# A change to a kernel

A Trainium2 kernel in Tile. Each change is traced through the code before it is run; then its result is given, and at the end why.

## The inputs

From the reference program:

~~~python
D_MODEL = 2048
BATCH = 1
SEQ = 256
DEPTH = 1
MLA_HEADS = 16
MLA_Q_RANK = 512
MLA_KV_RANK = 512
MLA_NOPE = 128
MLA_ROPE = 64
MLA_V = 128
MLA_QK_DIM = MLA_NOPE + MLA_ROPE
ROPE_THETA = 10000.0
FOX_HEADS = 16
FOX_HEAD_DIM = 128
FOX_FORGET_BIAS = 2.0
MLA_WIDTH = MLA_HEADS * MLA_V
FOX_WIDTH = FOX_HEADS * FOX_HEAD_DIM
MIX_WIDTH = MLA_WIDTH + FOX_WIDTH
Q_BLOCK = 128
PEER_HEADS = 8
PEER_QUERY_DIM = 256
PEER_HALF = PEER_QUERY_DIM // 2
PEER_N_KEYS = 128
PEER_N_EXPERTS = PEER_N_KEYS * PEER_N_KEYS
PEER_TOPK = 16
PEER_BLOCK = 128
NORM_EPS = 1e-6
IN_SPLIT_SIZES = (MLA_Q_RANK, MLA_KV_RANK, MLA_ROPE,
                  FOX_WIDTH, FOX_WIDTH, FOX_WIDTH, FOX_HEADS,
                  MLA_WIDTH, FOX_WIDTH)
IN_WIDTH = sum(IN_SPLIT_SIZES)
IN_SPLIT_POINTS = tuple(sum(IN_SPLIT_SIZES[:i + 1]) for i in range(len(IN_SPLIT_SIZES) - 1))
DEPTH_2 = 2
CHUNK = 64
LEFT_CHUNKS = 8
BAND = (LEFT_CHUNKS + 1) * CHUNK
MAX_REL = 128
N_MEM = 256
MIX_WIDTH_2 = D_MODEL
def setup_inputs(seed=0):
    out = dict(first_inputs(seed))
    for name, value in second_inputs(seed + 1).items():
        if name != "x":
            out[name + "_2"] = value
    return out
def setup_inputs(seed=0):
    import zlib
    import numpy as np
    out = dict(_drawn_inputs(seed))
    spreads = {}
    factors = {'mix_norm_g': 3.499,
     'b_gate': 6.941,
     'mla_q_latent_g': 7.222,
     'mla_kv_latent_g': 6.316,
     'mla_q_norm_g': 7.723,
     'mla_k_norm_g': 7.638,
     'fox_q_norm_g': 5.064,
     'fox_k_norm_g': 5.705,
     'mem_2': 7.218,
     'a_rel_bias_2': 8.0,
     'b_gate_w_2': 3.529,
     'b_gate_b_2': 8.0,
     'b_norm_g_2': 8.0,
     'w_mem_kv_2': 6.137}
    for name, (base, spread) in spreads.items():
        noise = np.random.default_rng([zlib.crc32(name.encode()), seed]).standard_normal(out[name].shape)
        drawn = base * np.exp(spread * noise) if base else spread * noise
        out[name] = __import__('jax').numpy.asarray(drawn.astype(out[name].dtype))
    for name, factor in factors.items():
        out[name] = (out[name] * factor).astype(out[name].dtype)
    return out
~~~

## The kernel

This version passes the check below. Parts that the changes do not touch are left out, as marked.

~~~python
import numpy as np
import concourse.bacc as _bacc
import concourse.bass as bass
import concourse.tile as tile
from concourse import bass_utils, mybir
from concourse._compat import with_exitstack
F = mybir.dt.float32
R = mybir.dt.float32r
B16 = mybir.dt.bfloat16
I32 = mybir.dt.int32
U32 = mybir.dt.uint32
AF = mybir.ActivationFunctionType
OP = mybir.AluOpType
AX = mybir.AxisListType
P = 128
D = 2048
KT = 16
NEG = -1.0e30
EPS = 1e-6
# ... lines 20 to 22 left out
SLOTS = {"b64": 24, "b512": 6, "k1": 6, "k2": 9, "k4": 21, "k16": 1}
SIZES = {"b64": 64, "b512": 512, "k1": 1024, "k2": 2048, "k4": 4096, "k16": 16384}
# ... lines 25 to 28 left out
def tile_kernel(ctx, tc, a, o):
# ... lines 30 to 36 left out
    V, S, G, PE = nc.vector, nc.scalar, nc.gpsimd, nc.tensor
    uid = [0]
    def new(shape, dt=F, cls=None):
        n = 4 if dt != B16 else 2
        for s in shape[1:]:
            n *= s
        if cls is None:
            cls = next(c for c in SIZES if SIZES[c] >= n)
        uid[0] += 1
        return ar.tile(list(shape), dt, tag=cls, bufs=SLOTS[cls], name=f"{cls}_{uid[0]}")
    def const(shape, name, dt=F):
        return cp.tile(list(shape), dt, tag=name, name=name)
    def psum(tag, shape=(P, 512), dt=F):
        uid[0] += 1
# ... lines 51 to 58 stand in the diff
            self.gen, self.done = gen, False
        def step(self):
            if not self.done:
                try:
                    next(self.gen)
                except StopIteration:
                    self.done = True
        def finish(self):
            while not self.done:
                self.step()
    def spawn(gen):
        t = Task(gen)
        tasks.append(t)
        return t
# ... lines 73 to 77 left out
    def later(n, fn):
        def gen():
            for _ in range(n):
                yield
            fn()
        return spawn(gen())
# ... lines 84 to 86 left out
    pos = [0]
# ... lines 88 to 97 left out
    def split(i):
        if i < len(srcs):
            _, kt, n = srcs[i]
            r = raws.pop(i)
            hi = wp.tile([P, kt, n], R, tag="whi", bufs=SPLIT_BUFS, name=f"whi{i}")
            lo = wp.tile([P, kt, n], R, tag="wlo", bufs=SPLIT_BUFS, name=f"wlo{i}")
            for k in parts(i, kt):
                S.copy(hi[:, k], r[:, k])
                V.tensor_sub(lo[:, k], r[:, k], hi[:, k].bitcast(F))
            splits[i] = (hi, lo)
    def nxt():
        i = pos[0]
        pos[0] += 1
        split(i + AHEAD)
        load_raw(i + AHEAD + RAW_BUFS)
        return splits.pop(i)
# ... lines 114 to 125 left out
    def sel(x, k):
        return x[k // 4][:, k % 4] if isinstance(x, list) else x[:, k]
    def chunk(src_list, xs, after, before=None, n=512):
        def fn():
            if before:
                before()
            xh, xl = xs()
            acc = [psum("acc") for _ in range(2)]
            k0, np_ = 0, len(src_list)
            for pi in range(np_):
                kt = src_list[pi][1]
                hi, lo = nxt()
                for k in range(kt):
                    for tt in range(2):
                        tk = slice(tt * P, tt * P + P)
                        mm3(acc[tt][:, :n], sel(xh, k0 + k)[:, tk], sel(xl, k0 + k)[:, tk], hi[:, k], lo[:, k],
                            pi == 0 and k == 0, pi == np_ - 1 and k == kt - 1)
                k0 += kt
                if pi == np_ - 1:
                    after(acc)
                tick()
        job(src_list, fn)
    def pieces(ap, n=512):
        return [(ap[i], 4, n) for i in range(ap.shape[0])]
    ident = const([P, P], "ident")
    identb = const([P, P], "identb", B16)
    maskb = const([P, P], "maskb", B16)
    nhalf = const([P, 16], "nhalf")
    def rstd(ss, n, inv, eps, scale=None):
        r = new([P, n])
        G.tensor_scalar(r, ss, inv, eps, op0=OP.mult, op1=OP.add)
        G.tensor_tensor(r, r, nhalf[:, :n], op=OP.pow)
        return r
    def transposes(ins, evac):
        for b0 in range(0, len(ins), 2):
            nb = min(2, len(ins) - b0)
            pt = psum("bt", (P, 2, 256))
            for b in range(nb):
                for tt in range(2):
                    PE.transpose(pt[:, b, tt * P:(tt + 1) * P], ins[b0 + b][tt], ident)
            evac(b0, nb, pt[:, :nb])
    def evac_split(hi, lo, gain=None):
        def f(b0, nb, pt):
            if gain is None:
                S.copy(hi[:, b0:b0 + nb], pt)
                V.tensor_sub(lo[:, b0:b0 + nb], pt, hi[:, b0:b0 + nb].bitcast(F))
            else:
                for b in range(nb):
                    g = gain[:, b0 + b:b0 + b + 1]
                    S.activation(hi[:, b0 + b], pt[:, b], AF.Copy, scale=g)
# ... lines 176 to 178 left out
    def square_sums(dst, src, scale):
        junk = new([P, src.shape[2]], cls="b512" if src.shape[2] <= 128 else "k2")
        for j in range(src.shape[1]):
            S.activation(junk, src[:, j], AF.Square, scale=scale, accum_out=dst[:, j:j + 1])
    def heads4(ap):
        return ap.rearrange("p (h d) -> p h d", h=4)
    def bcast(r, n):
        return r.unsqueeze(2).to_broadcast([P, r.shape[1], n])
    def log_sigmoid(x, n, parts=P):
        t, u, w = (new([parts, n]) for _ in range(3))
        V.tensor_scalar(t, x, -1.0, None, op0=OP.mult)
        V.tensor_tensor(t, t, x, op=OP.min)
# ... lines 191 to 193 left out
        V.tensor_scalar(u, t, 1.0, None, op0=OP.add)
        V.tensor_scalar(w, u, -1.0, None, op0=OP.add)
# ... lines 196 to 202 left out
        V.tensor_scalar(x, x, 0.0, None, op0=OP.min)
        V.tensor_sub(x, x, t)
    def causal_heads(parts, extra, bias, vt, y):
        prob, probT, rs = {}, {}, {}
        def scores(h):
            pp = parts(h)
            sc = psum("bs", (P, 3, P))
            for q1 in range(2):
                out = sc[:, 1:3].rearrange("p a b -> p (a b)") if q1 else sc[:, 0]
                n = 256 if q1 else P
                for i, (qT, kT) in enumerate(pp):
                    PE.matmul(out, qT[:, q1 * P:(q1 + 1) * P], kT[:, :n], start=i == 0,
                              stop=extra is None and i == len(pp) - 1)
                if extra is not None:
                    extra(h, out, sc[:, 2 if q1 else 0], n)
            src = sc
            if bias is not None:
                src = new([P, 3, P], cls="k2")
                b = bias(h)
                V.tensor_tensor(src[:, 1:3], sc[:, 1:3], b, op=OP.add)
                V.tensor_tensor(src[:, 0], sc[:, 0], b[:, 1], op=OP.add)
            m = new([P, 4])
            pr = new([P, 3, P], cls="k2")
            V.tensor_reduce(m[:, 0:1], src[:, 0], axis=AX.X, op=OP.max, negate=True)
            V.tensor_reduce(m[:, 1:2], src[:, 1:3], axis=AX.XY, op=OP.max, negate=True)
            S.activation(pr[:, 0], src[:, 0], AF.Exp, bias=m[:, 0:1], accum_out=m[:, 2:3])
            S.activation(pr[:, 1:3], src[:, 1:3], AF.Exp, bias=m[:, 1:2], accum_out=m[:, 3:4])
# ... lines 230 to 232 left out
        def trans(h):
            pr = prob.pop(h)
            pt = psum("bt", (P, 3, P))
            for i in range(3):
                PE.transpose(pt[:, i], pr[:, i], ident)
            t = new([P, 3, P], cls="k2")
            V.tensor_copy(t, pt)
            probT[h] = t
        def values(h):
            t, r = probT.pop(h), rs.pop(h)
# ... lines 243 to 246 left out
            for tt in range(2):
                S.activation(y[:, tt, h], py[:, tt], AF.Copy, scale=r[:, tt:tt + 1])
        for s in range(6):
            if s >= 2:
                values(s - 2)
            if 1 <= s <= 4:
                trans(s - 1)
            if s < 4:
                scores(s)
            yield
# ... lines 257 to 262 stand in the diff
            xh, xl = new([P, 4, 256], R), new([P, 4, 256], R)
            for k in parts(i, 4):
                load(xr[:, k], a["xT"][:, 4 * i:4 * i + 4][:, k])
                if i == 0 and k.start == 0:
                    load(gm, a["g_mix"])
                    load_raw(0)
            if i:
                load_raw(i)
            for j in range(4):
                g = gm[:, 4 * i + j:4 * i + j + 1]
                S.activation(xh[:, j], xr[:, j], AF.Copy, scale=g)
                V.scalar_tensor_tensor(xl[:, j], xr[:, j], g, xh[:, j].bitcast(F), op0=OP.mult, op1=OP.subtract)
            st["x"][0].append(xh)
            st["x"][1].append(xl)
            if i < AHEAD:
# ... lines 278 to 295 stand in the diff
            yield
# ... lines 297 to 335 stand in the diff
        rest = 2 * PI
        for bits in (7, 11, 15, None):
            c = rest if bits is None else np.floor(rest * 2.0 ** bits) / 2.0 ** bits
            rest -= c
            V.scalar_tensor_tensor(ang, k, -float(c), ang, op0=OP.mult, op1=OP.add)
        V.tensor_scalar(ang, ang, 3.1415925, -3.1415925, op0=OP.min, op1=OP.max)
        sn, cs = new([P, 2, 32]), new([P, 2, 32])
        yield
        S.activation(sn, ang, AF.Sin)
        S.activation(t, ang, AF.Sin, scale=0.5)
        yield
# ... lines 347 to 354 stand in the diff
                    V.scalar_tensor_tensor(tb[:, tt, i], g[:, half * 32:half * 32 + 32], scale, tr[:, tt],
                                           op0=OP.mult, op1=OP.mult)
            st["rope_" + nm] = tb
    def rope(dst, src, tb, tt, nh):
        def t(i):
            return tb[:, tt, i].unsqueeze(1).to_broadcast([P, nh, 32])
        x1, x2, o1, o2 = src[:, :, 0:32], src[:, :, 32:64], dst[:, :, 0:32], dst[:, :, 32:64]
        t1 = new([P, nh, 32])
        t2 = new([P, nh, 32])
        G.tensor_tensor(t1, x1, t(0), op=OP.mult)
        G.tensor_tensor(t2, x2, t(1), op=OP.mult)
        G.tensor_tensor(o1, t1, t2, op=OP.subtract)
        t1 = new([P, nh, 32])
        t2 = new([P, nh, 32])
# ... lines 369 to 406 stand in the diff
        ssk = const([P, 2], "kpe_ss")
        lf = new([P, 2, 16])
        bf = st["b_forget"]
        for tt in range(2):
            r = st["rx"][:, tt:tt + 1]
            V.tensor_scalar(kp[:, tt, 0], acc[tt][:, 0:64], r, None, op0=OP.mult)
            V.scalar_tensor_tensor(lf[:, tt], acc[tt][:, 64:80], r, bf, op0=OP.mult, op1=OP.add)
        cum = const([16, 256], "cum")
        st["kr"], st["ssk"], st["cum"] = kr, ssk, cum
        def gen():
            yield
            for tt in range(2):
                square_sums(ssk[:, tt:tt + 1], kp[:, tt], 1.0)
                rope(kr[:, tt], kp[:, tt], st["rope_k"], tt, 1)
            yield from log_sigmoid(lf.rearrange("p a b -> p (a b)"), 32)
            yield
            pc = psum("bs", (16, 2, P))
            PE.matmul(pc[:, 0], lf[:, 0], st["tri"], start=True, stop=True)
            PE.matmul(pc[:, 1], lf[:, 0], st["ones"], start=True, stop=False)
            PE.matmul(pc[:, 1], lf[:, 1], st["tri"], start=False, stop=True)
            S.activation(cum, pc.rearrange("p a b -> p (a b)"), AF.Copy, scale=-1.0)
        spawn(gen())
    yd = dp.tile([8, P, 2, 512], F, name="yd")
    def store_y(i, y):
        later(2, lambda: load(yd[i], y.rearrange("p a h d -> p a (h d)")))
    def norm_heads(acc, ss0, inv, key, gain, extra_scale=None, rope_src=None):
        outT = new([P, 4, 256])
        st[key] = outT
        ropeT = None
# ... lines 436 to 463 stand in the diff
                    S.copy(outT[:, b0:b0 + nb], pt)
                else:
                    S.activation(outT[:, b0:b0 + nb], pt, AF.Copy, scale=gain)
            transposes([[tok[:, tt, h] for tt in range(2)] for h in range(4)], ev)
            if rope_src is not None:
                yield
                transposes([[rt[:, tt, 2 * b:2 * b + 2].rearrange("p a b -> p (a b)") for tt in range(2)]
                            for b in range(2)], lambda b0, nb, pt: V.tensor_copy(ropeT[:, b0:b0 + nb], pt))
        return spawn(gen())
    att_queue = []
    def att_runner():
        while True:
# ... lines 476 to 478 left out
            for _ in att_queue.pop(0):
                yield
    def fox(g):
        def q_after(acc):
            st["fq_task"] = norm_heads(acc, None, 1.0 / P, ("fqT", g)[0] + str(g), st["gq_fox"], st["rx"])
        def k_after(acc):
            st["fk_task"] = norm_heads(acc, None, 1.0 / P, "fkT" + str(g), None, st["rx"])
        def v_after(acc):
            vt = new([P, 2, 4, P])
            for tt in range(2):
                S.activation(vt[:, tt].rearrange("p h d -> p (h d)"), acc[tt], AF.Copy, scale=st["rx"][:, tt:tt + 1])
            def gen():
                qT, kT = st.pop("fqT" + str(g)), st.pop("fkT" + str(g))
                for t in (st["fq_task"], st["fk_task"]):
                    while not t.done:
                        yield
                y = new([P, 2, 4, P])
                def extra(h, out, diag, n):
                    PE.matmul(out, ident[:16, 4 * g + h:4 * g + h + 1].to_broadcast([16, P]), st["cum"][:, :n], start=False, stop=False)
                    PE.matmul(diag, identb, maskb, start=False, stop=True)
                yield from causal_heads(lambda h: [(qT[:, h], kT[:, h])], extra, None, vt, y)
                store_y(4 + g, y)
# ... lines 501 to 505 left out
            return spawn(wait())
        return q_after, k_after, v_after
    def q_rope_after(j):
        def after(acc):
# ... lines 510 to 513 left out
            for tt in range(2):
                S.copy(raw[:, tt].rearrange("p h d -> p (h d)"), acc[tt])
            def gen():
                for tt in range(2):
                    t = new([P, 8, 64])
                    G.tensor_tensor(t, raw[:, tt], raw[:, tt], op=OP.mult)
                    V.tensor_reduce(sq[:, tt], t, axis=AX.X, op=OP.add)
                    rope(rot[:, tt], raw[:, tt], st["rope_q"], tt, 8)
                yield
            spawn(gen())
        return after
    def mla(g):
        def q_after(acc):
            j, h0 = g // 2, 4 * (g % 2)
            rot, sq = st["qrot", j], st["qss", j]
            st["mq", g] = norm_heads(acc, lambda tt: sq[:, tt, h0:h0 + 4], 1.0 / 192, "mqT%d" % g, st["gq_mla"],
                                     None, lambda tt: rot[:, tt, h0:h0 + 4])
        def k_after(acc):
            st["mk", g] = norm_heads(acc, lambda tt: st["ssk"][:, tt:tt + 1].to_broadcast([P, 4]), 1.0 / 192,
                                     "mkT%d" % g, None, None,
                                     lambda tt: st["kr"][:, tt].to_broadcast([P, 4, 64]))
        def v_after(acc):
            vt = new([P, 2, 4, P])
            for tt in range(2):
                S.copy(vt[:, tt].rearrange("p h d -> p (h d)"), acc[tt])
            qT, qr, kT, kr = (st.pop(n % g) for n in ("mqT%d", "mqT%d_r", "mkT%d", "mkT%d_r"))
            tq, tk = st["mq", g], st["mk", g]
            def gen():
                while not (tq.done and tk.done):
                    yield
                y = new([P, 2, 4, P])
                def parts(h):
                    pr = slice(64 * (h % 2), 64 * (h % 2) + 64)
                    return [(qT[:, h], kT[:, h]), (qr[pr, h // 2], kr[pr, h // 2])]
                def extra(h, out, diag, n):
                    PE.matmul(diag, identb, maskb, start=False, stop=True)
                yield from causal_heads(parts, extra, None, vt, y)
                store_y(g, y)
            st["att", g] = spawn(gen())
        return q_after, k_after, v_after
# ... lines 554 to 563 stand in the diff
    def mla_job(g, j):
        cq, ckv = lambda: st["cq"], lambda: st["ckv"]
        if j == 0:
            chunk(pieces(a["wq_up"][g // 2:g // 2 + 1]), cq, q_rope_after(g // 2))
        elif j == 1:
            chunk(pieces(a["wq_up"][2 + g:3 + g]), cq, mla(g)[0])
        else:
            w = a["wkv_up"]
            i = g if j == 2 else 4 + g
            chunk(pieces(w[i:i + 1]), ckv, mla(g)[j - 1])
    def gate(c):
        def before():
            bg = new([P, 512])
            load(bg, row(a["b_gate"], 512, off=512 * c))
# ... lines 578 to 580 left out
        def after(acc):
            bg, y = st.pop(("gin", c))
# ... lines 583 to 585 left out
            for tt in range(2):
                V.scalar_tensor_tensor(z[:, tt], acc[tt], st["rx"][:, tt:tt + 1], bg, op0=OP.mult, op1=OP.add)
            def gen():
                S.activation(z, z, AF.Sigmoid)
                G.tensor_tensor(z, z, y, op=OP.mult)
                yield
                yield
                transposes([[z[:, tt, b * P:(b + 1) * P] for tt in range(2)] for b in range(4)],
                           evac_split(hi, lo))
            st["mT_task", c] = spawn(gen())
        chunk(pieces(w1[13 + c]), xs, after, before=before)
    def wout(kg, first=False, last=False):
        for n in range(4):
            def fn(n=n):
                if first and n == 0:
                    xa = new([P, 2, D], cls="k16")
# ... lines 602 to 604 left out
                for j in range(2):
# ... lines 606 to 614 left out
                    if j == 1:
                        xa = st["xa"]
                        for tt in range(2):
                            xc = xa[:, tt, n * 512:(n + 1) * 512]
                            V.tensor_tensor(xc, acc[tt], xc, op=OP.add)
# ... lines 620 to 623 left out
    def x_ready(n):
        if n == 0:
            st["x_ss"] = new([P, 2, 4])
            st["h2"] = ([], [])
            gf = const([P, KT], "g_ffn")
# ... lines 629 to 633 left out
        def gen():
            yield
            junk = new([P, 512])
            for tt in range(2):
                S.activation(junk, xa[:, tt, n * 512:(n + 1) * 512], AF.Square, accum_out=st["x_ss"][:, tt, n:n + 1])
            transposes([[xa[:, tt, (4 * n + b) * P:(4 * n + b + 1) * P] for tt in range(2)] for b in range(4)],
                       evac_split(hi, lo, st["g_ffn"][:, 4 * n:4 * n + 4]))
            if n == 3:
                ss = new([P, 2])
                V.tensor_reduce(ss, st["x_ss"], axis=AX.X, op=OP.add)
                r = rstd(ss, 2, 1.0 / D, EPS)
                rh = const([P, 2], "rh")
                G.tensor_copy(rh, r)
                st["rh"] = rh
                load(xd, xa)
            yield
        st["xr", n] = spawn(gen())
# ... lines 651 to 653 left out
    for g in range(1, 4):
        for j in range(3):
            mla_job(*small.pop(0))
            fox_job(g, j)
    for c in range(4, 8):
        mla_job(*small.pop(0))
        gate(c)
    mla_job(*small.pop(0))
# ... lines 662 to 671 left out
    xd = dp.tile([P, 2, D], F, name="xd")
    slot = {}
    def peer_start():
# ... lines 675 to 677 left out
        io = const([P, P], "iota")
        load(io, row(a["c_iota"], P))
        st["sk"], st["iota"] = sk, io
        for nm in ("s", "i"):
            slot[nm] = new([P, 2, KT, 16], cls="k2")
        t = new([P, 3, 2, P])
        for i, nm in enumerate(("i1", "i2", "gt")):
            slot[nm] = t[:, i]
    def peer_q(c):
        def after(acc):
            tok = new([P, 2, 512])
            for tt in range(2):
                S.activation(tok[:, tt], acc[tt], AF.Copy, scale=st["rh"][:, tt:tt + 1])
            qT = new([P, 4, 256])
            def gen():
                yield
                transposes([[tok[:, tt, b * P:(b + 1) * P] for tt in range(2)] for b in range(4)],
                           lambda b0, nb, pt: S.copy(qT[:, b0:b0 + nb], pt))
                yield
                scs = []
                for tt in range(2):
                    p4 = psum("bs", (P, 4, P))
                    for b in range(4):
                        PE.matmul(p4[:, b], qT[:, b, tt * P:(tt + 1) * P], st["sk"][c // 2][:, 4 * (c % 2) + b],
                                  start=True, stop=True)
                    sc = new([P, 4, P])
                    S.copy(sc, p4)
                    scs.append(sc)
                yield
                for tt in range(2):
                    for b in range(4):
                        top16(slot["s"][:, tt, 4 * c + b], slot["i"][:, tt, 4 * c + b], scs[tt][:, b], P)
                        if b % 2:
                            yield
            st["pq", c] = spawn(gen())
        chunk(pieces(a["w_peer_q"][c]), lambda: st["h2"], after, before=peer_start if c == 0 else None)
    def top16(val, idx, src, n):
        iu = new([P, 16], U32)
        rest = new([P, n])
        V.max(val[:, 0:8], src)
        V.max_index(iu[:, 0:8], val[:, 0:8], src)
        V.match_replace(rest, val[:, 0:8], src, -3.0e38)
# ... lines 720 to 722 left out
    def route():
# ... lines 724 to 729 left out
        for tt in range(2):
            s, ix = slot["s"][:, tt], slot["i"][:, tt]
            ts, tp = new([P, 8, 16]), new([P, 8, 16])
            for h in range(8):
                cand = new([P, 16, 16])
                V.tensor_tensor(cand, s[:, 2 * h].unsqueeze(2).to_broadcast([P, 16, 16]),
                                s[:, 2 * h + 1].unsqueeze(1).to_broadcast([P, 16, 16]), op=OP.add)
# ... lines 737 to 739 left out
            V.tensor_scalar(hi, tp, 1.0 / 16, -0.46875, op0=OP.mult, op1=OP.add)
            V.tensor_scalar(hi, hi, 12582912.0, None, op0=OP.add)
            V.tensor_scalar(hi, hi, 12582912.0, None, op0=OP.subtract)
            V.scalar_tensor_tensor(lo, hi, -16.0, tp, op0=OP.mult, op1=OP.add)
            i16 = st["iota"][:, :16]
            for which, sel, nm in ((0, hi, "i1"), (1, lo, "i2")):
                for h0 in range(0, 8, 2):
                    eq = new([P, 2, 16, 16], cls="k2")
                    V.tensor_tensor(eq, sel[:, h0:h0 + 2].unsqueeze(3).to_broadcast([P, 2, 16, 16]),
                                    i16.unsqueeze(1).unsqueeze(1).to_broadcast([P, 2, 16, 16]), op=OP.is_equal)
                    src = ix.rearrange("p (h c) k -> p h c k", c=2)[:, h0:h0 + 2, which]
                    G.tensor_tensor(eq, eq, src.unsqueeze(2).to_broadcast([P, 2, 16, 16]), op=OP.mult)
                    V.tensor_reduce(slot[nm][:, tt, 16 * h0:16 * h0 + 32].rearrange("p (h k) -> p h k", h=2), eq,
                                    axis=AX.X, op=OP.add)
# ... lines 754 to 756 left out
            V.tensor_tensor(ts, ts, nm8.unsqueeze(2).to_broadcast([P, 8, 16]), op=OP.add)
            S.activation(ts, ts, AF.Exp)
            V.tensor_reduce(sm, ts, axis=AX.X, op=OP.add)
            V.reciprocal(sm, sm)
            V.tensor_tensor(slot["gt"][:, tt].rearrange("p (h k) -> p h k", h=8), ts,
                            sm.unsqueeze(2).to_broadcast([P, 8, 16]), op=OP.mult)
            yield
            pt = psum("bt", (P, 3, P))
            for i, nm in enumerate(("i1", "i2", "gt")):
                PE.transpose(pt[:, i], slot[nm][:, tt], ident)
# ... lines 767 to 769 left out
            S.copy(ghT[:, tk], pt[:, 2])
            V.tensor_sub(glT[:, tk], pt[:, 2], ghT[:, tk].bitcast(F))
            yield
            for tb in range(4 * tt, 4 * tt + 4):
                stage = new([P, P, 32])
                ohs = None
                for t0 in list(range(32 * tb, 32 * tb + 32, 4)) + [None]:
                    prev, ohs = ohs, None
                    if t0 is not None:
                        ohs = (t0, *(new([P, 4, P], R) for _ in range(3)))
                        io = st["iota"]
                        for j in range(4):
                            t = t0 + j
                            G.tensor_scalar(ohs[1][:, j], io, sT["i1"][:, t:t + 1], None, op0=OP.is_equal)
                            for dst, g in ((ohs[2], ghT.bitcast(F)), (ohs[3], glT)):
                                V.tensor_scalar(dst[:, j], io, sT["i2"][:, t:t + 1], g[:, t:t + 1],
                                                op0=OP.is_equal, op1=OP.mult)
                    if prev is not None:
# ... lines 788 to 793 left out
                        S.copy(stage[:, :, q:q + 4], pg.rearrange("p j i -> p i j"))
                    if t0 is not None:
# ... lines 796 to 798 left out
    def expert_u(c):
        def after(acc):
            tok = new([P, 2, 512])
            for tt in range(2):
                V.tensor_scalar(tok[:, tt], acc[tt], st["rh"][:, tt:tt + 1], None, op0=OP.mult)
            aT = new([P, 4, 256])
            def gen():
                yield
                transposes([[tok[:, tt, b * P:(b + 1) * P] for tt in range(2)] for b in range(4)],
                           lambda b0, nb, pt: S.activation(aT[:, b0:b0 + nb], pt, AF.Gelu))
                yield
                yield
                load(ad[c], aT.rearrange("p a b -> p (a b)"))
            st["u", c] = spawn(gen())
        def before():
# ... lines 814 to 819 left out
        chunk(pieces(a["peer_u"][c]), lambda: st["h2"], after, before=before)
# ... lines 821 to 826 left out
    def gate_mul(c):
        at, gt = st.pop(("vin", c))
# ... lines 829 to 831 left out
        S.copy(hi, at)
        V.tensor_sub(lo, at, hi.bitcast(F))
        st["w", c] = (hi, lo)
    def expert_v(c0, last):
        for n in range(4):
            def fn(n=n):
                if n == 0 and c0 == 0:
                    st["xa"] = new([P, 2, D], cls="k16")
                    load(st["xa"], xd)
                if n == 0 and not last:
                    gate_in(c0 + 2)
                    gate_in(c0 + 3)
                if n in (2, 3) and not last:
                    gate_mul(c0 + n)
                acc = [psum("acc") for _ in range(2)]
                for j in range(2):
                    wh, wl = st["w", c0 + j]
# ... lines 849 to 854 left out
                    if j == 1:
                        xa = st["xa"]
                        for tt in range(2):
                            xc = xa[:, tt, n * 512:(n + 1) * 512]
                            V.tensor_tensor(xc, acc[tt], xc, op=OP.add)
# ... lines 860 to 865 left out
            job([(a["peer_v"][c0 + j, n], 4, 512) for j in range(2)], fn)
    def mem_tile(j):
# ... lines 868 to 872 left out
        S.copy(hi, raw)
        G.tensor_tensor(lo, raw, hi.bitcast(F), op=OP.subtract)
        st["mem"][0].append(hi)
        st["mem"][1].append(lo)
    def x2_ready(n, plain=True):
# ... lines 878 to 882 left out
        def gen():
            yield
            transposes([[xa[:, tt, (4 * n + b) * P:(4 * n + b + 1) * P] for tt in range(2)] for b in range(4)],
                       evac_split(hi, lo))
            yield
        return spawn(gen())
    def to_heads(key, scale):
        def after(acc):
            tok = new([P, 2, 512])
            outT = new([P, 4, 256])
            st[key] = outT
            for tt in range(2):
                S.activation(tok[:, tt], acc[tt], AF.Copy, scale=scale)
            def gen():
                yield
                transposes([[tok[:, tt, b * P:(b + 1) * P] for tt in range(2)] for b in range(4)],
                           lambda b0, nb, pt: V.tensor_copy(outT[:, b0:b0 + nb], pt))
            st[key + "_task"] = spawn(gen())
        return after
    def to_tokens(key):
        def after(acc):
            vt = new([P, 2, 4, P])
            st[key] = vt
            for tt in range(2):
                S.copy(vt[:, tt].rearrange("p h d -> p (h d)"), acc[tt])
        return after
    def mem_kv(l):
        chunk(pieces(a["w_mem_kv"][l, 0]), lambda: st["mem"], to_heads("memk", 1.0))
        chunk(pieces(a["w_mem_kv"][l, 1]), lambda: st["mem"], to_tokens("memv"))
    def gate_logits(l):
        def after(acc):
            tok = new([P, 2, 16])
            for tt in range(2):
                S.copy(tok[:, tt], acc[tt])
# ... lines 917 to 920 left out
            load(gb, row(a["gate_b"], 256, off=256 * l))
            def gen():
                yield
                pt = psum("bt", (16, 2, P))
                for tt in range(2):
                    PE.transpose(pt[:, tt], tok[:, tt], ident)
                lrT = new([16, 2, P])
                V.tensor_copy(lrT, pt)
                yield
                pl = psum("bs", (P, 2, 256))
                for tt in range(2):
                    PE.matmul(pl[:, tt], lrT[:, tt], gw, start=True, stop=True)
                V.tensor_tensor(lg, pl, gb.unsqueeze(1).to_broadcast([P, 2, 256]), op=OP.add)
                f = lg.rearrange("p a b -> p (a b)")
                yield from log_sigmoid(f, 512)
                V.tensor_scalar(f, f, 1.0 / 16, None, op0=OP.mult)
            st["lg_task"] = spawn(gen())
        return after
    def gla(l):
# ... lines 940 to 943 left out
        def gen():
            while not (tq.done and tl.done):
                yield
            ws = new([P, 4, 8, P], cls="k16")
# ... lines 948 to 953 left out
            load(gg, row(a["b_norm_g"], P, off=P * l))
            ss = new([P, 2, 4])
            yield
            for hp in range(2):
                kx = new([P, P])
                for tt in range(2):
# ... lines 960 to 970 left out
                    V.tensor_tensor(qf, f, q.unsqueeze(1).to_broadcast([P, 8, P]), op=OP.mult)
                    V.tensor_tensor(f, f, k.unsqueeze(1).to_broadcast([P, 8, P]), op=OP.mult)
                    if tt == 0:
                        G.tensor_copy(kx, f[:, 7])
                    yield
                    for e in range(2):
# ... lines 977 to 986 left out
                        V.tensor_reduce(at, prod.rearrange("p l i -> p i l"), axis=AX.X, op=OP.add)
                        if tt:
# ... lines 989 to 991 left out
                            S.copy(ax, px)
# ... lines 993 to 997 left out
                        S.copy(y[:, tt, h], po)
                        S.activation(at, po, AF.Square, accum_out=ss[:, tt, h:h + 1])
            r = rstd(ss.rearrange("p a b -> p (a b)"), 8, 1.0 / P, EPS)
            for tt in range(2):
                V.tensor_tensor(y[:, tt], y[:, tt], bcast(r[:, 4 * tt:4 * tt + 4], P), op=OP.mult)
                G.tensor_tensor(y[:, tt], y[:, tt], gg.unsqueeze(1).to_broadcast([P, 4, P]), op=OP.mult)
        st["y_task", 2] = spawn(gen())
    def band(l, g):
# ... lines 1006 to 1009 left out
        def gen():
            while not (tq.done and tk.done):
                yield
            bs = new([P, 4, 2, P])
            load(bs, a["a_bias"][l, :, 4 * g:4 * g + 4])
            yield from causal_heads(lambda h: [(qT[:, h], kT[:, h])], None, lambda h: bs[:, h], vt, y)
        st["y_task", g] = spawn(gen())
    def memory(l):
# ... lines 1018 to 1021 left out
        def gen():
            while not (tq.done and tk.done):
                yield
            pend = {}
            for s in range(6):
                if s >= 2:
                    h = s - 2
                    pT, r = pend.pop(("t", h))
                    py = psum("bs", (P, 2, P))
                    for tt in range(2):
                        for m in range(2):
                            PE.matmul(py[:, tt], pT[:, 2 * tt + m], vt[:, m, h], start=m == 0, stop=m == 1)
                    for tt in range(2):
                        S.activation(y[:, tt, h], py[:, tt], AF.Copy, scale=r[:, tt:tt + 1])
                if 1 <= s <= 4:
                    h = s - 1
                    pr, r = pend.pop(("p", h))
                    pt = psum("bt", (P, 4, P))
                    for i in range(4):
                        PE.transpose(pt[:, i], pr[:, i // 2, (i % 2) * P:(i % 2) * P + P], ident)
                    pT = new([P, 4, P])
                    V.tensor_copy(pT, pt)
                    pend["t", h] = (pT, r)
                if s < 4:
                    h = s
                    sc = psum("bs", (P, 2, 256))
                    for tt in range(2):
                        PE.matmul(sc[:, tt], qT[:, h, tt * P:tt * P + P], kT[:, h], start=True, stop=True)
                    m, r = new([P, 4]), new([P, 2])
                    V.tensor_reduce(m[:, 0:2], sc, axis=AX.X, op=OP.max, negate=True)
                    pr = new([P, 2, 256])
                    for tt in range(2):
                        S.activation(pr[:, tt], sc[:, tt], AF.Exp, bias=m[:, tt:tt + 1], accum_out=m[:, 2 + tt:3 + tt])
                    V.reciprocal(r, m[:, 2:4])
                    pend["p", h] = (pr, r)
                yield
# ... lines 1058 to 1071 left out
            def gen():
                yield
                transposes([[z[:, tt, b * P:(b + 1) * P] for tt in range(2)] for b in range(4)], evac_split(hi, lo))
# ... lines 1075 to 1082 left out
        def gen():
            xa, mv = st["xa"], st["stats"]
            ag, nb = new([P, 2, 2]), new([P, 2])
            for tt in range(2):
                V.bn_aggr(ag[:, tt], mv[:, tt])
            r = rstd(ag[:, :, 1], 2, 1.0, LN_EPS)
            V.scalar_tensor_tensor(nb, ag[:, :, 0], -1.0, r, op0=OP.mult, op1=OP.mult)
            for n in range(4):
                gb = st.pop(("gb", n))
                for tt in range(2):
                    xc = xa[:, tt, n * 512:(n + 1) * 512]
                    S.activation(xc, xc, AF.Identity, scale=r[:, tt:tt + 1], bias=nb[:, tt:tt + 1])
                    V.tensor_tensor(xc, xc, gb[:, 0], op=OP.mult)
                    V.tensor_tensor(xc, xc, gb[:, 1], op=OP.add)
                    if l == 1:
                        load(o[:, tt, n * 512:(n + 1) * 512], xc)
                if l == 0:
                    yield
                    x2_ready(n)
            if l == 0:
                yield
                load(xd, xa)
# ... lines 1105 to 1134 left out
    def layer(l):
# ... lines 1136 to 1143 left out
        def to_pairs(acc, b, scale):
            tok, outT = new([P, 2, 256]), st["bqk"]
            for tt in range(2):
                S.activation(tok[:, tt], acc[tt][:, 0:256], AF.Copy, scale=scale)
            def gen():
                yield
                transposes([[tok[:, tt, i * P:(i + 1) * P] for tt in range(2)] for i in range(2)],
                           lambda b0, nb, pt: V.tensor_copy(outT[:, b + b0:b + b0 + nb], pt))
# ... lines 1152 to 1185 left out
    for c0 in range(0, 32, 2):
# ... lines 1187 to 1190 left out
def prep(inp):
# ... lines 1192 to 1208 left out
    d["w1"] = tiles(w[:, np.concatenate(cols)])
# ... lines 1210 to 1219 left out
    gq, gk = f("mla_q_norm_g")[0], f("mla_k_norm_g")[0]
# ... lines 1221 to 1234 left out
    half = lambda m: ca(m.reshape(2, 4, 4, 128, -1).transpose(0, 1, 3, 2, 4))
# ... lines 1236 to 1275 left out
~~~

## The check

Each version is built for the chip and then run in the instruction-level simulator with its race detector on. The run must end, and the outputs must be finite and agree with the reference within bounds. A version can fail by a data race, a semaphore race, a deadlock, NaN or inf, wrong values, a read of memory that it has not written, or a refusal by the build. The simulator fills memory that was never written with NaN and refuses most reads of bytes that still belong to an earlier tile. Tile gives a tile its slot at its first write; tiles of one tag take their slots in the order in which the code first writes them, while other ready work may be reordered; a deadlock over slots is found when the kernel is built.

## Change 1, to the kernel above

~~~diff
--- before.py
+++ after.py
@@ -51,8 +51,8 @@
         return ps.tile(list(shape), dt, tag=tag, bufs=4 if tag == "acc" else 2, name=f"{tag}_{uid[0]}")
     def row(ap, n, off=0, parts=P):
         return bass.AP(tensor=ap.tensor, offset=off, ap=[[0, parts], [1, n]])
-    def load(dst, src):
-        nc.sync.dma_start(dst, src)
+    def load(dst, src, q=None):
+        (q or nc.sync).dma_start(dst, src)
     tasks = []
     class Task:
         def __init__(self, gen):
@@ -257,6 +257,7 @@
     st = {}
     def start():
         gm = const([P, KT], "g_mix")
+        V.memset(nhalf, -0.5)
         st["x"] = ([], [])
         for i in range(4):
             xr = new([P, 4, 256])
@@ -278,18 +279,34 @@
                 split(i)
         load_raw(4)
     def start2():
+        q = nc.gpsimd
+        xt = new([P, 2, D], cls="k16")
+        st["xt0"] = xt
+        for nm, shape in (("g_lat", [P, 8]), ("g_heads", [P, 8])):
+            st[nm] = const(shape, nm)
+            load(st[nm], a[nm], q)
+        load(ident, a["c_ident"], q)
+        tmp = new([P, 192])
+        st["pos"], st["freq"] = new([P, 2], I32), tmp[:, 160:192]
+        load(st["pos"], a["positions"], q)
+        load(st["freq"], row(a["c_freq"], 32), q)
+        for i, nm in enumerate(("q", "k")):
+            st["g_rope_" + nm] = tmp[:, 64 * i:64 * i + 64]
+            load(st["g_rope_" + nm], row(a["g_rope_" + nm], 64), q)
+        st["b_forget"] = const([P, 16], "b_forget")
+        load(st["b_forget"], row(a["b_forget"], 16), q)
+        st["causal"] = new([P, P])
+        load(st["causal"], a["c_causal"], q)
+        st["tri"], st["ones"] = const([P, P], "tri"), const([P, P], "ones")
+        load(st["tri"], a["c_tri"], q)
         spawn(start2_gen())
     def start2_gen():
-        load(ident, a["c_ident"])
-        V.memset(nhalf, -0.5)
-        V.tensor_copy(identb, ident)
-        xt = new([P, 2, D], cls="k16")
-        ss = new([P, 2])
+        xt = st["xt0"]
+        rx = const([P, 2], "rx")
+        st["rx"] = rx
+        ss, part = new([P, 2]), new([P, 2, 4])
         for tt in range(2):
             load(xt[:, tt], a["x"][:, tt])
-        part = new([P, 2, 4])
-        rx = const([P, 2], "rx")
-        st["rx"] = rx
         yield
         for tt in range(2):
             square_sums(part[:, tt], heads4(xt[:, tt]), 1.0)
@@ -297,39 +314,23 @@
         V.tensor_reduce(ss, part, axis=AX.X, op=OP.add)
         r = rstd(ss, 2, 1.0 / D, EPS)
         G.tensor_copy(rx, r)
-        mk = new([P, P])
-        load(mk, a["c_causal"])
-        V.tensor_copy(maskb, mk)
-        gk = const([P, 8], "g_heads")
-        load(gk, a["g_heads"])
+        V.memset(st["ones"], 1.0)
+        V.tensor_copy(identb, ident)
+        V.tensor_copy(maskb, st.pop("causal"))
+        gk = st["g_heads"]
         st["gq_mla"], st["gq_fox"] = const([P, 1], "gq_mla"), const([P, 1], "gq_fox")
-        V.tensor_mul(st["gq_mla"], gk[:, 0:1], gk[:, 1:2])
-        V.tensor_scalar(st["gq_mla"], st["gq_mla"], 192.0 ** -0.5, None, op0=OP.mult)
-        V.tensor_mul(st["gq_fox"], gk[:, 2:3], gk[:, 3:4])
-        V.tensor_scalar(st["gq_fox"], st["gq_fox"], 128.0 ** -0.5, None, op0=OP.mult)
-        gl = const([P, 8], "g_lat")
-        load(gl, a["g_lat"])
-        st["g_lat"] = gl
-        tri = const([P, P], "tri")
-        load(tri, a["c_tri"])
-        ones = const([P, P], "ones")
-        V.memset(ones, 1.0)
-        bf = const([P, 16], "b_forget")
-        load(bf, row(a["b_forget"], 16))
-        st["b_forget"] = bf
-        st["tri"], st["ones"] = tri, ones
-        st["xt0"] = xt
+        for nm, i, d in (("gq_mla", 0, 192.0), ("gq_fox", 2, 128.0)):
+            V.tensor_mul(st[nm], gk[:, i:i + 1], gk[:, i + 1:i + 2])
+            V.tensor_scalar(st[nm], st[nm], d ** -0.5, None, op0=OP.mult)
     def rope_tables():
         spawn(rope_tables_gen())
     def rope_tables_gen():
-        pi = new([P, 2], I32)
-        load(pi, a["positions"])
-        pf, fr = new([P, 2]), new([P, 32])
-        V.tensor_copy(pf, pi)
-        load(fr, row(a["c_freq"], 32))
+        pf, fr = new([P, 2]), st["freq"]
+        V.tensor_copy(pf, st["pos"])
         ang, k, t = new([P, 2, 32]), new([P, 2, 32]), new([P, 2, 32])
         for tt in range(2):
             V.tensor_scalar(ang[:, tt], fr, pf[:, tt:tt + 1], None, op0=OP.mult)
+        yield
         magic = 12582912.0
         V.tensor_scalar(k, ang, 0.5 / PI, magic, op0=OP.mult, op1=OP.add)
         V.tensor_scalar(k, k, magic, None, op0=OP.subtract)
@@ -347,8 +348,7 @@
         V.tensor_mul(cs, t, t)
         V.tensor_scalar(cs, cs, -2.0, 1.0, op0=OP.mult, op1=OP.add)
         for nm, scale in (("q", 192.0 ** -0.5), ("k", 1.0)):
-            g = new([P, 64])
-            load(g, row(a["g_rope_" + nm], 64))
+            g = st["g_rope_" + nm]
             tb = const([P, 2, 4, 32], "rope_" + nm)
             for tt in range(2):
                 for i, (half, tr) in enumerate(((0, cs), (1, sn), (0, sn), (1, cs))):
@@ -369,38 +369,36 @@
         G.tensor_tensor(t1, x1, t(2), op=OP.mult)
         G.tensor_tensor(t2, x2, t(3), op=OP.mult)
         G.tensor_tensor(o2, t1, t2, op=OP.add)
-    def latent(which):
+    def latent_cols(which, c0, c1):
         def after(acc):
-            ss, part = new([P, 2]), new([P, 2, 2])
+            if c0 == 0:
+                st[which + "_tok"] = new([P, 2, 512])
+            tok = st[which + "_tok"]
+            for tt in range(2):
+                S.activation(tok[:, tt, c0:c1], acc[tt][:, 0:c1 - c0], AF.Copy, scale=st["rx"][:, tt:tt + 1])
+            if c1 < 512:
+                return
             if "lat" not in st:
                 st["lat"] = new([P, 2, 2, 4, 256], R, cls="k16")
             hi, lo = (st["lat"][:, which == "ckv", i] for i in range(2))
             st[which] = (hi, lo)
-            halves = [t if isinstance(t, tuple) else (t[:, 0:256], t[:, 256:512]) for t in acc]
             def gen():
+                ss = new([P, 2])
+                yield
+                square_sums(ss, tok, 1.0)
+                r = rstd(ss, 2, 1.0 / 512, EPS)
+                yield
                 for tt in range(2):
-                    for i, t in enumerate(halves[tt]):
-                        square_sums(part[:, tt, i:i + 1], t.unsqueeze(1), st["rx"][:, tt:tt + 1])
-                V.tensor_reduce(ss, part, axis=AX.X, op=OP.add)
-                r = rstd(ss, 2, 1.0 / 512, EPS)
-                G.tensor_mul(r, r, st["rx"])
-                yield
-                tok = new([P, 2, 512])
-                for tt in range(2):
-                    n = 0
-                    for t in halves[tt]:
-                        w = t.shape[1]
-                        V.tensor_scalar(tok[:, tt, n:n + w], t, r[:, tt:tt + 1], None, op0=OP.mult)
-                        n += w
+                    V.tensor_scalar(tok[:, tt], tok[:, tt], r[:, tt:tt + 1], None, op0=OP.mult)
                 yield
                 g = st["g_lat"][:, 0:4] if which == "cq" else st["g_lat"][:, 4:8]
                 transposes([[tok[:, tt, b * P:(b + 1) * P] for tt in range(2)] for b in range(4)],
                            evac_split(hi, lo, g))
-            st[which + "_task"] = spawn(gen())
+            spawn(gen())
         return after
     def kv_after(acc):
+        latent_cols("ckv", 296, 512)(acc)
         kpe_after([t[:, 216:296] for t in acc])
-        latent("ckv")([(half["a"][tt][:, 0:296], acc[tt][:, 0:216]) for tt in range(2)])
     def kpe_after(acc):
         kp = const([P, 2, 1, 64], "kpe")
         kr = const([P, 2, 1, 64], "kpe_rot")
@@ -436,28 +434,28 @@
         if rope_src is not None:
             ropeT = new([P, 2, 256])
             st[key + "_r"] = ropeT
+        tok = new([P, 2, 4, P])
+        for tt in range(2):
+            f = tok[:, tt].rearrange("p h d -> p (h d)")
+            if extra_scale is None:
+                S.copy(f, acc[tt])
+            else:
+                S.activation(f, acc[tt], AF.Copy, scale=extra_scale[:, tt:tt + 1])
         def gen():
             ss = new([P, 8])
-            for tt in range(2):
-                square_sums(ss[:, tt * 4:tt * 4 + 4], heads4(acc[tt]),
-                            1.0 if extra_scale is None else extra_scale[:, tt:tt + 1])
+            yield
+            square_sums(ss, tok.rearrange("p a h d -> p (a h) d"), 1.0)
             if ss0 is not None:
                 for tt in range(2):
                     G.tensor_tensor(ss[:, tt * 4:tt * 4 + 4], ss[:, tt * 4:tt * 4 + 4], ss0(tt), op=OP.add)
             r = rstd(ss, 8, inv, EPS)
-            r2 = r
-            if extra_scale is not None:
-                for tt in range(2):
-                    G.tensor_scalar(r[:, tt * 4:tt * 4 + 4], r[:, tt * 4:tt * 4 + 4],
-                                    extra_scale[:, tt:tt + 1], None, op0=OP.mult)
-            yield
-            tok = new([P, 2, 4, P])
-            for tt in range(2):
-                V.tensor_tensor(tok[:, tt], heads4(acc[tt]), bcast(r2[:, tt * 4:tt * 4 + 4], P), op=OP.mult)
+            yield
+            for tt in range(2):
+                V.tensor_tensor(tok[:, tt], tok[:, tt], bcast(r[:, tt * 4:tt * 4 + 4], P), op=OP.mult)
             if rope_src is not None:
                 rt = new([P, 2, 4, 64])
                 for tt in range(2):
-                    G.tensor_tensor(rt[:, tt], rope_src(tt), bcast(r2[:, tt * 4:tt * 4 + 4], 64), op=OP.mult)
+                    G.tensor_tensor(rt[:, tt], rope_src(tt), bcast(r[:, tt * 4:tt * 4 + 4], 64), op=OP.mult)
             yield
             def ev(b0, nb, pt):
                 if gain is None:
@@ -554,10 +552,9 @@
     jobs.append(start)
     xs = lambda: st["x"]
     w1 = a["w1"]
-    chunk(pieces(w1[0]), xs, latent("cq"))
+    chunk(pieces(w1[0]), xs, latent_cols("cq", 0, 512))
     jobs.insert(1, start2)
-    half = {}
-    chunk(pieces(a["w1s"][0], 296), xs, lambda acc: half.update(a=acc), before=rope_tables, n=296)
+    chunk(pieces(a["w1s"][0], 296), xs, latent_cols("ckv", 0, 296), before=rope_tables, n=296)
     chunk(pieces(a["w1s"][1], 296), xs, kv_after, n=296)
     def fox_job(g, j):
         chunk(pieces(w1[1 + 3 * g + j]), xs, fox(g)[j])
~~~

### Trace

1. The diff, hunk by hunk.
- `load` gains `q`; the default stays `nc.sync`.
- `start` gains `V.memset(nhalf, -0.5)`, removed from `start2_gen`.
- `start2` now names `xt` (tag k16), a `tmp` of [P,192] (768 bytes, tag k1), `pos` (b64), `causal` (512 bytes, b512) and several constants, and loads all but `xt` through `nc.gpsimd`.
- `start2_gen` keeps the `xt` loads, the sums, the reduce and the write of `rx`, then `ones`, `identb`, `maskb` and the two gains.
- `rope_tables_gen` reads `st["pos"]`, `st["freq"]` and `st["g_rope_*"]`, and gains a `yield`.
- `latent` becomes `latent_cols`, which copies the PSUM accumulators to a k4 tile inside `after`, scaled by `rx`. `kv_after` and the calls follow it; `half` goes.
- `norm_heads` copies `acc` to `tok` inside the outer function instead of in its generator.

2. `nhalf`. Its first reader is `rstd`, `G.tensor_tensor(r, r, nhalf[:, :n], op=OP.pow)`. `start` is the first job, and `start2_gen` is spawned by the second. The memset comes before every `rstd` in code order, so Tile orders the pair. This closes.

3. The loads on the GPSIMD queue. `pos` is I32 from `positions`, the same destination dtype as before. The others are F tiles from the same arrays the earlier sync loads used without a cast, and a cast would be allowed on this queue anyway: the Trainium skill's DMA page ties casts to SWDGE. Destinations are SBUF, never PSUM. In `tmp`, columns 0:64 and 64:128 take the two gains and 160:192 takes the frequencies; columns 128:160 are never written and no printed line reads them. Legal and disjoint.

4. Names. `st["causal"]` is set in `start2` and popped once in `start2_gen`. `g_heads`, `g_lat`, `tri`, `ones` and `b_forget` are all set in `start2`. `st["ones"]` is written by the memset in `start2_gen` and read by `kpe_after`'s generator, which is spawned two chunks later. These close by name. Whether an omitted line reads `st["cq_task"]`, which is no longer set, is not printed.

5. `rx` is the moved read that needs the loop run by hand. The new reader is in `after`, outside any generator: `S.activation(tok[:, tt, c0:c1], acc[tt][:, 0:c1 - c0], AF.Copy, scale=st["rx"][:, tt:tt + 1])`. The writer is `G.tensor_copy(rx, r)` in `start2_gen`. Does the writer come first in the code's order of issue?

6. The steps of `start2_gen`. First step: `st["rx"] = rx`, the two `xt` loads, `yield`. Then `for tt in range(2):` with `square_sums(...)`, followed by source line 296, which is shown outside the hunks as a `yield` indented twelve columns, so it lies inside the loop. Second step: sums for tt = 0. Third step: sums for tt = 1. Fourth step: `V.tensor_reduce`, `rstd`, `G.tensor_copy(rx, r)` and the rest. `rx` is thus written only in the fourth resumption.

7. The ticks. `spawn` only builds a `Task` and appends it; it does not step it. `start` calls no `tick` in its printed lines, and `start2` calls only `spawn`. The job after them is `chunk(pieces(w1[0]), xs, latent_cols("cq", 0, 512))`. The operand `xs` is four tiles of four k-tiles, so with kt = 4 there are four pieces. The loop in `fn` runs:
- pi = 0: matmuls, `tick()` gives the first step.
- pi = 1: `tick()` gives the second step, sums for tt = 0.
- pi = 2: `tick()` gives the third step, sums for tt = 1.
- pi = 3: matmuls, then `if pi == np_ - 1: after(acc)`, and only then `tick()`, the fourth step.

So `after` issues the two activations one tick before `rx` has any writer.

8. Did the old code have the same order? Old `latent` read `st["rx"]` only inside `gen`. That task was appended in `after` and first stepped by the fourth tick, behind `start2_gen` if tasks are stepped in list order, so its `square_sums(..., st["rx"])` could follow the write. The old margin was exactly zero ticks, and moving the read from `gen` into `after` uses more than that. The body of `tick` and the loop over `jobs` are left out; the printed calls give one step per piece, and nothing printed gives `start2_gen` an extra one.

9. The consequence. `st["rx"]` exists as a name from the first step, so Python raises no KeyError. The tile itself has no earlier write when the activation is traced. Tile's dependency tracking makes the later `G.tensor_copy` wait for this reader, not the reverse, so no scheduling can repair it. The scale operand is a [P,1] pointer into `rx`, whose bytes are never written at that point.

10. Remaining places. `latent_cols("ckv", 0, 296)` and `kv_after` come later: by chunk 1 the fourth step has run, so `rx` is written. Columns 0:296 and 296:512 fill `tok`, and 512 - 296 = 216 matches `t[:, 216:296]` for the 80 remaining columns. `kpe_after` is called second but reads other columns.

11. Rope tables. The generator is spawned in `before` of chunk 1. With the new `yield` its resumptions are: angles; range reduction; the two Sin; the tables. Four ticks in chunk 1 complete them, before `kpe_after`'s generator calls `rope` with `st["rope_k"]`. This closes.

12. `norm_heads`. `tok` is [P,2,4,P], 4096 bytes, tag k4, and `rearrange("p a h d -> p (a h) d")` gives eight rows of 128, matching `ss` of 8. Copying early frees the accumulators sooner but holds a k4 slot longer. The total of live k4 tiles against 21 cannot be formed from the printed lines. For k16, `xt` is last read in the third step on the printed lines, before `lat` is first written, so the one slot can pass on.

13. Weighing. The read of `rx` by the first `latent_cols` activations ahead of its only write is certain on every schedule if the printed ticks are all the ticks. Its symptom is a read of unwritten memory, found before any NaN could reach an output. A k4 slot cycle is only possible. The forecast is therefore a failure by the uninitialised read, with the omitted job loop as the one reservation.

Verdict before the run: it reads memory that it has not written, or goes out of bounds (chance of passing: 22 in 100).

### Result

The version read memory that it had not written, or went out of bounds.

~~~text
RuntimeError: Attempt to read data for sbuf tensor rx_215 (id: 44) accessed memory that's uninitialized
~~~

## Trying a fix

Step 7 found this fault: `rx_215` is the const `rx`, read as `scale` by the first `latent_cols` copy before `G.tensor_copy(rx, r)`. The copy must follow that write; finishing the writer's task inside `after` guarantees it and keeps the early copy.

~~~diff
--- before.py
+++ after.py
@@ -300,5 +300,5 @@
         st["tri"], st["ones"] = const([P, P], "tri"), const([P, P], "ones")
         load(st["tri"], a["c_tri"], q)
-        spawn(start2_gen())
+        st["rx_task"] = spawn(start2_gen())
     def start2_gen():
         xt = st["xt0"]
@@ -375,4 +375,5 @@
                 st[which + "_tok"] = new([P, 2, 512])
             tok = st[which + "_tok"]
+            st["rx_task"].finish()
             for tt in range(2):
                 S.activation(tok[:, tt, c0:c1], acc[tt][:, 0:c1 - c0], AF.Copy, scale=st["rx"][:, tt:tt + 1])
~~~

`finish` runs `start2_gen` to its end before either `latent_cols` activation is issued, however many steps remain, so `rx` has its writer first. Later calls find the task done. On the printed ticks only one step moves forward, and it takes no PSUM tile. The k16 slot order stays `xt`, then `lat`. What remains is a fault that this one hid, one that shows only later in the simulated run, such as a race or wrong values. Chance of passing: 77 in 100.

The patched version passed the check.

The run confirms that tracing `rx`'s write before the copy removes the fault; the patched version was not run on a chip. The patch cures it and keeps the change whole. On the printed ticks it gives up only the place of the fourth resumption, whose `ones`, `identb`, `maskb` and gain lines are now also traced ahead of the first latent copies. Other printed readers of `rx` come later and need no mending.

## Why change 1 failed

The deciding rule comes from the code and from Tile's tracking: a reader traced first gets no dependency on a later write. Before the change the read sat in `latent`'s `gen`, first stepped by the fourth tick, behind `start2_gen` if tasks run in list order; the body of `tick` is not printed.

A chip (not run) would scale the first latent by whatever bytes lay in `rx`. The latent norm that follows cancels a positive scale except for `EPS`, so the result could be harmed too, for instance by a zero, negative or NaN value.

The trace in hindsight. Steps 6 and 7 decided it: the write in the fourth resumption against `after` ahead of the fourth tick. Step 8 traced what had protected the old read. Step 1 slips on one point: `ones` is also named in `start2` and not loaded there, as step 4 has it. Steps 7 and 8 rested on the left-out body of `tick` and the job loop. The failing run agrees with their count; the patched version does not test it, since `finish` works for any number of resumptions left. The k4 slot cycle that step 12 left open and step 13 called only possible does not occur in the patched version, which leaves `norm_heads` as the change wrote it. Whether a left-out line reads `st["cq_task"]`, raised in step 4, did not stop that version either.

To carry over. When a read moves out of a generator into code that runs at once, count the resumptions the writing generator needs and the ticks issued before that code. The write must be traced first, for Tile does not order a read after a write that comes later in the code.
